# A change to a kernel

A Trainium2 kernel in Tile. Each change is traced through the code before it is run; then its result is given, and at the end why.

## The inputs

From the reference program:

~~~python
D_MODEL = 1024
BATCH = 1
SEQ = 512
DEPTH = 2
CHUNK = 64
N_META = 16
N_HEADS_A = 8
HEAD_DIM = 64
D_A = N_HEADS_A * HEAD_DIM
N_IDX_HEADS = 8
IDX_DIM = HEAD_DIM
TOPK_MAX = 256
POOL_WINDOWS = (2, 4, 8, 16)
N_POOL_GROUPS = len(POOL_WINDOWS)
D_B = D_MODEL // 2
POOL_GROUP_DIM = D_B // N_POOL_GROUPS
Q_BLOCK = 128
ROPE_THETA = 10000.0
EPS = 1e-6
NEG_INF = -1e30
IN_WIDTHS = (D_A, HEAD_DIM, HEAD_DIM, D_A, D_B, D_B, N_IDX_HEADS * IDX_DIM, IDX_DIM, N_IDX_HEADS, 2 * D_MODEL)
D_IN = sum(IN_WIDTHS)
kernel_name = 'hybrid_dsa_pool_gated_block'
_drawn_inputs = setup_inputs
def setup_inputs(seed: int = 0) -> dict:
    key = jax.random.key(seed)
    ks = jax.random.split(key, 12)
    def nrm(k, shape, scale):
        return scale * jax.random.normal(k, shape, jnp.float32)
    return {
        'x': nrm(ks[0], (BATCH, SEQ, D_MODEL), 1.0),
        'meta_tokens': nrm(ks[1], (N_META, D_MODEL), 1.0),
        'norm_gain': 1.0 + nrm(ks[2], (DEPTH, D_MODEL), 0.05),
        'w_in': nrm(ks[3], (DEPTH, D_MODEL, D_IN), D_MODEL ** -0.5),
        'q_norm_gain': 1.0 + nrm(ks[4], (DEPTH, HEAD_DIM), 0.05),
        'k_norm_gain': 1.0 + nrm(ks[5], (DEPTH, HEAD_DIM), 0.05),
        'pool_w': nrm(ks[6], (DEPTH, N_POOL_GROUPS, POOL_GROUP_DIM, POOL_GROUP_DIM), POOL_GROUP_DIM ** -0.5),
        'pool_b': nrm(ks[7], (DEPTH, D_B), 0.02),
        'pool_scale': 1.0 + nrm(ks[8], (DEPTH, D_B), 0.1),
        'w_branch_a': nrm(ks[9], (DEPTH, D_A, D_MODEL), D_A ** -0.5),
        'w_branch_b': nrm(ks[10], (DEPTH, D_B, D_MODEL), D_B ** -0.5),
        'w_out': nrm(ks[11], (DEPTH, D_MODEL, D_MODEL), D_MODEL ** -0.5),
    }
def setup_inputs(seed=0):
    import zlib
    import numpy as np
    out = dict(_drawn_inputs(seed))
    spreads = {}
    factors = {'q_norm_gain': 8.0, 'k_norm_gain': 8.0, 'pool_b': 6.016}
    for name, (base, spread) in spreads.items():
        noise = np.random.default_rng([zlib.crc32(name.encode()), seed]).standard_normal(out[name].shape)
        drawn = base * np.exp(spread * noise) if base else spread * noise
        out[name] = jnp.asarray(drawn.astype(out[name].dtype))
    for name, factor in factors.items():
        out[name] = (out[name] * factor).astype(out[name].dtype)
    return out
~~~

## The kernel

This version passes the check below. Parts that the changes do not touch are left out, as marked.

~~~python
from collections import deque
from contextlib import ExitStack
import concourse.bass as bass
import concourse.tile as tile
from concourse import mybir
from concourse._compat import with_exitstack
F32 = mybir.dt.float32
F32R = mybir.dt.float32r
# ... lines 9 to 15 stand in the diff
NM = 16
NH = 8
HD = 64
EPS = 1e-6
BIG = 1e30
TAKEN = -3e38
# ... lines 22 to 51 stand in the diff
        chunks += [[(w_rows(w_a[l], c, 512), 0)] for c in (0, 512)]
        chunks += [[(w_rows(w_out[l], c, 256), 0)] for c in (0, 256, 512, 768)]
    W = {"load": 0, "prep": 0, "use": 0}
# ... lines 55 to 69 left out
    def w_prep_enqueue():
# ... lines 71 to 79 left out
        def step(s):
            r = raws[c][s]
            a, b = s * kt // 2, (s + 1) * kt // 2
            act.copy(hi[:, a:b], r)
            dve.tensor_sub(lo[:, a:b], r, f(hi[:, a:b]))
            if s == 1:
                del raws[c]
# ... lines 87 to 95 stand in the diff
        w_prep_enqueue()
        return w
    pend = deque()
    fill = deque()
    count = [0]
    rate = [1]
    def later(fn, n=2):
        pend.append((count[0] + n, fn))
    def pump(n=1):
        for _ in range(n):
            while fill:
                try:
                    next(fill[0])
# ... lines 109 to 116 stand in the diff
        for p in due:
# ... lines 118 to 169 stand in the diff
        gk = tmp.tile([128, 64], F32, tag="gk", name="gk", bufs=1)
        gp.tensor_scalar(gk, gains[:, 1, l], -0.125, None, op0=OP.mult)
        gq = gains[:, 0, l]
        def bc(g):
            return g[:, None, :].to_broadcast([128, 5, 64])
# ... lines 175 to 186 stand in the diff
    HT = {}
    def norm_half(l, hf, rstd):
        a, n = (0, HB) if hf == 0 else (HB, T - HB)
        rb = bank("a")
        for t in ((0, 1, 2) if hf == 0 else (3, 4)):
            s, m = TOK[t]
            pe.transpose(rb[:, s - a:s - a + m], rstd[:m, t:t + 1].to_broadcast([m, 128]), ident[:m, :m])
        hi = one.tile([128, KT, n], F32R, tag=f"h{hf}hi", name=f"h{hf}hi")
        lo = one.tile([128, KT, n], F32R, tag=f"h{hf}lo", name=f"h{hf}lo")
        HT[hf] = (hi, lo)
        for k in range(KT):
            t = tmp.tile([128, HB], F32, tag="tt", name="t", bufs=6)
            dve.scalar_tensor_tensor(t[:, :n], res[:, k, a:a + n], parT[:, l * 8 + k:l * 8 + k + 1], rb[:, :n],
                                     op0=OP.mult, op1=OP.mult)
            act.copy(hi[:, k], t[:, :n])
            (gp if k % 2 else dve).tensor_sub(lo[:, k], t[:, :n], f(hi[:, k]))
    def tok_group(t, w):
        s, m = TOK[t]
        hf = 0 if t <= 2 else 1
        o = s - hf * HB
        hi, lo = HT[hf]
        ps = bank("d")
        for k in range(KT):
            for j, (h, ww) in enumerate(((hi, w[0]), (hi, w[1]), (lo, w[0]))):
                pe.matmul(ps[:m, :256], h[:, k, o:o + m], ww[:, k, :], start=k == 0 and j == 0,
                          stop=k == KT - 1 and j == 2)
        return ps
    def dense(w, mt_, hf, o, n, rhs, kt=KT):
        ps = bank("d")
        hi, lo = rhs
        wh, wl = w
        for k in range(kt):
            lh, ll = wh[:, k, mt_ * 128:(mt_ + 1) * 128], wl[:, k, mt_ * 128:(mt_ + 1) * 128]
            for j, (a, b) in enumerate(((lh, hi), (lh, lo), (ll, hi))):
                pe.matmul(ps[:, :n], a, b[:, k, o:o + n], start=k == 0 and j == 0, stop=k == kt - 1 and j == 2)
        return ps
    def swapped(ap, h):
        return ap.rearrange("p (h a d) -> p h a d", h=h, a=2)[:, :, ::-1, :]
    def kv_post(l, t, ps):
        s, m = TOK[t]
        p2 = ps[:m, :256].rearrange("p (g c) -> p g c", g=2)[:, :, 0:64]
        sq = tmp.tile([128, 64], F32, tag="tt", name="sq", bufs=6)
        ss = small(1, "ss")
        act.activation(sq[:m], ps[:m, 0:64], AF.Square, accum_out=ss[:m])
        rk = small(1, "rk")
        inv_rms(rk[:m], ss[:m], HD)
# ... lines 233 to 261 stand in the diff
        t1 = tmp.tile([128, HB], F32, tag="tt", name="t1", bufs=6)
        t2 = tmp.tile([128, HB], F32, tag="tt", name="t2", bufs=6)
        v1 = t1[:m, :256].rearrange("p (h d) -> p h d", h=4)
        if normed:
            sq = tmp.tile([128, HB], F32, tag="tt", name="sq", bufs=6)
            act.activation(sq[:m, :256], ps[:m, :256], AF.Square)
            ss = small(4, "ss4")
            dve.tensor_reduce(ss[:m], sq[:m, :256].rearrange("p (h d) -> p h d", h=4), axis=AX.X, op=OP.add)
            rq = small(4, "rq")
# ... lines 271 to 277 stand in the diff
        gp.tensor_tensor(t1[:m, :256], t1[:m, :256], t2[:m, :256], op=OP.add)
        if normed:
            dve.tensor_tensor(v1, v1, rq[:m, :, None].to_broadcast([m, 4, 64]), op=OP.mult)
        qs = tmp.tile([128, 4, 128], F32R, tag="P", name="qs", bufs=3)
# ... lines 282 to 302 stand in the diff
                SC[i] = tmp.tile([128, n], F32, tag=f"sc{i}", name=f"sc{i}", bufs=1)
                dve.tensor_scalar(SC[i], r[:, :n], wsg[:, i, 0:1], 0.0, op0=OP.mult, op1=OP.add)
            else:
                dve.scalar_tensor_tensor(SC[i], r[:, :n], wsg[:, i, h:h + 1], SC[i], op0=OP.mult, op1=OP.add)
            yield
        if g == 1:
            dve.memset(SC[i][0:64, n - 64:n], -BIG)
    def topk_steps(tiles):
        for rnd in range(16):
# ... lines 312 to 321 stand in the diff
            dve.tensor_scalar(SC[i], SC[i], TAKEN, BIG, op0=OP.not_equal, op1=OP.mult)
            if i == 0:
                dve.memset(SC[0][0:64, n - 64:n], BIG)
# ... lines 325 to 416 stand in the diff
            tp = bank("d" if k % 2 else "a")
            for t in ts_:
                s, m = TOK[t]
# ... lines 420 to 454 stand in the diff
                    dst = qm[:, 4 * g:4 * g + 4, :]
                else:
# ... lines 457 to 468 stand in the diff
            for mi in range(2):
                j = 2 * c + mi
                for hf, a, n, o in halves:
                    ps = dense(w, mi, hf, o, n, HT[hf])
                    th = tmp.tile([128, HB], F32, tag="tt", name="th", bufs=6)
# ... lines 474 to 479 stand in the diff
        mlo = one.tile([128, 4, T], F32R, tag="Alo", name="mlo")
        def mix(j, u, pj, l=l, pw=pw, sb=sb, mhi=mhi, mlo=mlo, halves=halves):
            for hf, a, n, o in halves:
                ps = bank("a")
                pe.matmul(ps[:, :n], pw[:, j, :], pj[:, 16 + a:16 + a + n], start=True, stop=True)
                b = parT[:, 16 + 4 * l + j:17 + 4 * l + j]
                s = psc[:, 4 * l + j:4 * l + j + 1]
                d = sb[:, j, a:a + n]
                dve.scalar_tensor_tensor(d, ps[:, :n], b, d, op0=OP.add, op1=OP.mult)
# ... lines 489 to 499 stand in the diff
                    act.copy(u[:, 16 + a:16 + a + n], ps[:, :n])
                    group_done()
                cur, spare = u, None
# ... lines 503 to 509 stand in the diff
                wnd = float(2 << j)
# ... lines 511 to 517 stand in the diff
            for mi in range(2):
                j = j0 + mi
                if dst is None:
                    ta[j] = tmp.tile([128, T], F32, tag="B", name="ta", bufs=9)
                for hf, a, n, o in halves:
                    ps = dense(w, mi, hf, o, n, HT[hf])
# ... lines 524 to 548 stand in the diff
            w = chunk()
            for mi in range(4):
                j = 4 * c + mi
                for hf, a, n, o in halves:
                    ps = dense(w, mi, hf, a, n, (mhi, mlo), kt=4)
                    d = zb[:, j, a:a + n]
# ... lines 555 to 569 stand in the diff
            Z[hf] = (one.tile([128, KT, nn], F32R, tag=f"h{hf}hi", name=f"z{hf}hi"),
                     one.tile([128, KT, nn], F32R, tag=f"h{hf}lo", name=f"z{hf}lo"))
        for c in range(2):
            w = chunk()
            for mi in range(4):
                j = 4 * c + mi
                for hf, a, n, o in halves:
                    ps = dense(w, mi, hf, a, n, (ahi, alo), kt=4)
                    d = ta[j][:, a:a + n]
                    dve.scalar_tensor_tensor(d, d, 1.0, ps[:, :n], op0=OP.add, op1=OP.mult)
                    dve.tensor_add(d, d, zb[:, j, a:a + n])
                    act.copy(Z[hf][0][:, j, o:o + n], d)
# ... lines 582 to 608 stand in the diff
                    pe.matmul(sp[:m, t:t + 1], sq[:, s:s + m], ones, start=True, stop=True)
# ... lines 610 to 616 stand in the diff
                for t in range(1, 5):
                    s, m = TOK[t]
                    hf = 0 if t <= 2 else 1
                    o = s - hf * HB
                    tp = bank("a")
                    for b in range(2):
                        pe.transpose(tp[:, b * 128:(b + 1) * 128], res[:, 2 * c + b, s:s + 128], ident)
                    rt = tmp.tile([128, HB], F32, tag="tt", name="rt", bufs=6)
                    act.copy(rt[:, :256], tp[:, :256])
                    hi, lo = Z[hf]
                    ps = bank("d")
                    for k in range(KT):
                        for jj, (h, ww) in enumerate(((hi, w[0]), (hi, w[1]), (lo, w[0]))):
                            pe.matmul(ps[:, :256], h[:, k, o:o + m], ww[:, k, :], start=k == 0 and jj == 0,
                                      stop=k == KT - 1 and jj == 2)
                    ot = tmp.tile([128, HB], F32, tag="tt", name="ot", bufs=6)
# ... lines 633 to 640 stand in the diff
    0x3dcccccd, 0x3d99940d, 0x3d6655c2, 0x3d2cba15, 0x3d0186e3, 0x3cc2434f, 0x3c91ad39, 0x3c5a7bf2,
    0x3c23d70a, 0x3bf5b9b0, 0x3bb8449c, 0x3b8a2e77, 0x3b4f3e38, 0x3b1b690d, 0x3ae91528, 0x3aaec98e,
    0x3a83126f, 0x3a44948c, 0x3a136a16, 0x39dd1725, 0x39a5cb60, 0x3978a815, 0x393a7753, 0x390bd472]
def _tables():
    import numpy as np
    inv = np.array(_INV_FREQ, np.uint32).view(np.float32)
    ang = (np.arange(T, dtype=np.float32)[:, None] * inv[None, :]).astype(np.float64)
# ... lines 648 to 661 stand in the diff
    import concourse.bacc as bacc
# ... lines 663 to 669 stand in the diff
    args.append(nc.dram_tensor("out_0_dram", _OUT, F32, kind="ExternalOutput").ap())
    with tile.TileContext(nc) as tc:
        tile_block(tc, *args)
    r = run_bass_kernel_spmd(nc, [arrays], core_ids=[0])
    return r.results[0]["out_0_dram"]
~~~

## The check

Each version is built for the chip and then run in the instruction-level simulator with its race detector on. The run must end, and the outputs must be finite and agree with the reference within bounds. A version can fail by a data race, a semaphore race, a deadlock, NaN or inf, wrong values, a read of memory that it has not written, or a refusal by the build. The simulator fills memory that was never written with NaN and refuses most reads of bytes that still belong to an earlier tile. Tile gives a tile its slot at its first write; tiles of one tag take their slots in the order in which the code first writes them, while other ready work may be reordered; a deadlock over slots is found when the kernel is built.

## Change 1, to the kernel above

~~~diff
--- before.py
+++ after.py
@@ -9,7 +9,8 @@
 AF = mybir.ActivationFunctionType
 OP = mybir.AluOpType
 AX = mybir.AxisListType
-MANUAL = True
+def mark(label):
+    pass
 D = 1024
 KT = D // 128
 T = 528
@@ -22,30 +23,35 @@
 IDX_SCALE = (NH ** -0.5) * (HD ** -0.5)
 TOK = [(0, 16), (16, 128), (144, 128), (272, 128), (400, 128)]
 HB = 272
+NCOL = 968
+LB = 6
+LAG = 1
+R_TOPK = 1.0
+S_TOPK = 2
+R_ATT = 1.15
 NK = [144, 272, 400, 528]
 KPARTS = [[(0, 272)], [(0, 272)], [(0, 400)], [(0, 272), (272, 256)]]
 @with_exitstack
-def tile_block(ctx: ExitStack, tc: tile.TileContext, x, meta, norm_g, w_in, qn_g, kn_g, pool_w, pool_b, pool_s,
-               w_a, w_b, w_out, c_tab, out):
+def tile_block(ctx: ExitStack, tc: tile.TileContext, x, meta, w_in, pool_w, w_a, w_b, w_out, rows, hgain, c_tab, out):
     nc = tc.nc
     pe, act, dve, gp = nc.tensor, nc.scalar, nc.vector, nc.gpsimd
     one = ctx.enter_context(tc.tile_pool(name="one", bufs=1))
     wpool = ctx.enter_context(tc.tile_pool(name="wpool", bufs=2))
     tmp = ctx.enter_context(tc.tile_pool(name="tmp", bufs=2))
     psum = ctx.enter_context(tc.tile_pool(name="psum", bufs=4, space=bass.MemoryType.PSUM))
-    if MANUAL:
-        ctx.enter_context(tc.manual_schedule())
+    ctx.enter_context(tc.manual_schedule(engines={mybir.EngineType.PE}))
     def f(ap):
         return ap.bitcast(F32)
-    def bank(tag):
-        return psum.tile([128, 512], F32, tag=tag, name=tag)
+    BANKS = {"d": 3, "a": 4, "v": 1}
+    def bank(tag, dt=F32):
+        return psum.tile([128, 512], dt, tag=tag, name=tag, bufs=BANKS[tag])
     def w_rows(w, c0, cols):
         return w.rearrange("(k p) e -> p k e", p=128)[:, :, c0:c0 + cols]
     chunks = []
     for l in range(2):
         wi = w_rows(w_in[l], 0, w_in.shape[2])
         chunks.append([(wi[:, :, 512:640], 0), (wi[:, :, 2688:2816], 128)])
-        order = [2176, 2432, 0, 256, 1664, 1920, 1152, 1408, 3784, 640, 896, 4040, 4296, 4552]
+        order = [2176, 2432, 1664, 1920, 1408, 1152, 0, 640, 896, 256, 3784, 4040, 4296, 4552]
         chunks += [[(wi[:, :, c:c + 256], 0)] for c in order]
         chunks += [[(w_rows(w_b[l], c, 512), 0)] for c in (0, 512)]
         chunks += [[(wi[:, :, c:c + 256], 0)] for c in (2760, 3016, 3272, 3528)]
@@ -87,9 +93,11 @@
                 w_load()
         prep_q.append(lambda: step(0))
         prep_q.append(lambda: step(1))
-    def chunk():
+    def flush_prep():
         while prep_q:
             prep_q.popleft()()
+    def chunk():
+        flush_prep()
         c = W["use"]
         W["use"] += 1
         w = ready.pop(c)
@@ -109,8 +117,17 @@
                     break
                 except StopIteration:
                     fill.popleft()
+    credit = [0.0]
+    anchors = deque()
+    def last_dve():
+        for ins in reversed(nc.cur_bb.bb.instructions):
+            if ins.engine == mybir.EngineType.DVE:
+                return ins
     def group_done():
         count[0] += 1
+        anchors.append(last_dve())
+        if len(anchors) > LAG + 1:
+            anchors.popleft()
         if prep_q:
             prep_q.popleft()()
         due = [p for p in pend if p[0] <= count[0]]
@@ -118,52 +135,61 @@
             pend.remove(p)
         for p in due:
             p[1]()
-        pump(rate[0])
+        credit[0] += rate[0]
+        n = int(credit[0])
+        credit[0] -= n
+        pump(n)
     def flush():
         while pend:
             pend.popleft()[1]()
     def drain():
         while fill:
             pump()
-    consts = one.tile([128, 832], F32, name="consts")
+    warm = one.tile([128, 1], F32, name="warm")
+    ones = one.tile([128, 1], F32, name="ones")
+    dve.memset(ones, 1.0)
+    act.activation(warm, ones, AF.Exp)
+    consts = one.tile([128, NCOL], F32, name="consts")
     par = one.tile([32, 128], F32, name="par")
     gains = one.tile([128, 2, 2, 64], F32, name="gains")
     xt = one.tile([128, 4, D], F32, tag="C", name="xt")
     mt = one.tile([16, D], F32, tag="Alo", name="mt")
-    nc.scalar.dma_start(mt, meta)
-    for t in range(2):
-        nc.scalar.dma_start(xt[:, t, :], x[0, t * 128:(t + 1) * 128, :])
-    nc.sync.dma_start(consts[:, :128], c_tab[:, :128])
+    dma = nc.sync.dma_start
+    dma(consts[:, :328], c_tab[:, :328])
+    dma(mt, meta)
+    dma(xt[:, 0, :], x[0, 0:128, :])
+    dma(par, rows)
+    dma(xt[:, 1, :], x[0, 128:256, :])
     w_load()
     for t in range(2, 4):
-        nc.scalar.dma_start(xt[:, t, :], x[0, t * 128:(t + 1) * 128, :])
-    gp.dma_start(par[0:16], norm_g.rearrange("l (k p) -> (l k) p", p=128))
-    gp.dma_start(par[16:24], pool_b.rearrange("l (k p) -> (l k) p", p=128))
-    gp.dma_start(par[24:32], pool_s.rearrange("l (k p) -> (l k) p", p=128))
-    gp.dma_start(consts[:, 128:], c_tab[:, 128:])
-    gp.dma_start(gains[:, 0], bass.AP(tensor=qn_g.tensor, offset=qn_g.offset, ap=[[0, 128], [64, 2], [1, 64]]))
-    gp.dma_start(gains[:, 1], bass.AP(tensor=kn_g.tensor, offset=kn_g.offset, ap=[[0, 128], [64, 2], [1, 64]]))
+        dma(xt[:, t, :], x[0, t * 128:(t + 1) * 128, :])
+    dma(consts[:, 328:], c_tab[:, 328:])
+    dma(gains, bass.AP(tensor=hgain.tensor, offset=hgain.offset, ap=[[0, 128], [128, 2], [64, 2], [1, 64]]))
     w_load()
     ident = consts[:, 0:128]
-    ctab = consts[:, 128:448].rearrange("p (t d) -> p t d", t=5)
-    stab = consts[:, 448:768].rearrange("p (t d) -> p t d", t=5)
-    rect = consts[:, 768:832].rearrange("p (g c) -> p g c", g=4)
-    ones = one.tile([128, 1], F32, name="ones")
-    dve.memset(ones, 1.0)
+    rect = consts[:, 128:192].rearrange("p (g c) -> p g c", g=4)
+    repl = consts[:16, 192:320]
+    hmask = consts[:, 320:328]
+    ctab = consts[:, 328:648].rearrange("p (t d) -> p t d", t=5)
+    stab = consts[:, 648:968].rearrange("p (t d) -> p t d", t=5)
+    identr = one.tile([128, 128], F32R, name="identr")
+    act.copy(identr, ident)
     mhalf = one.tile([128, 1], F32, name="mhalf")
     dve.memset(mhalf, -0.5)
     parT = one.tile([128, 32], F32, name="parT")
     psc = one.tile([128, 8], F32, name="psc")
     res = one.tile([128, KT, T], F32, name="res")
-    KK = one.tile([128, 4, T], F32R, name="KK")
+    KK = one.tile([128, 2, T], F32R, name="KK")
+    KI = {}
     V = one.tile([128, 4, 64], F32, name="V")
     VM = one.tile([16, 64], F32, name="VM")
     wab = one.tile([128, 4, NH], F32, name="wab")
     wsg = one.tile([128, 4, NH], F32, name="wsg")
     Cq = one.tile([128, 5, 64], F32, name="Cq")
     Sq = one.tile([128, 5, 64], F32, name="Sq")
-    CK = one.tile([128, 5, 2, 64], F32, name="CK")
-    SK = one.tile([128, 5, 2, 64], F32, name="SK")
+    Ck = one.tile([128, 5, 64], F32, name="Ck")
+    Sk = one.tile([128, 5, 64], F32, name="Sk")
+    BV = one.tile([128, 4, 2, 64], F32, name="BV")
     def small(n, name):
         return tmp.tile([128, n], F32, tag=f"sm{n}", name=name, bufs=6)
     def tables(l):
@@ -175,12 +201,9 @@
         def sw(g):
             return g.rearrange("p (a d) -> p a d", a=2)[:, None, ::-1, :].to_broadcast([128, 5, 2, 32])
         s4 = stab.rearrange("p t (a d) -> p t a d", a=2)
-        gp.tensor_tensor(CK[:, :, 0, :], ctab, bc(gk), op=OP.mult)
-        gp.tensor_tensor(SK[:, :, 0, :].rearrange("p t (a d) -> p t a d", a=2), s4, sw(gk), op=OP.mult)
-        gp.tensor_copy(CK[:, :, 1, :], ctab)
-        gp.tensor_copy(SK[:, :, 1, :], stab)
-        gp.tensor_tensor(Cq, ctab, bc(gq), op=OP.mult)
-        gp.tensor_tensor(Sq.rearrange("p t (a d) -> p t a d", a=2), s4, sw(gq), op=OP.mult)
+        for tab, g, w in ((Ck, gk, Sk), (Cq, gq, Sq)):
+            gp.tensor_tensor(tab, ctab, bc(g), op=OP.mult)
+            gp.tensor_tensor(w.rearrange("p t (a d) -> p t a d", a=2), s4, sw(g), op=OP.mult)
     def inv_rms(o, i, n):
         gp.tensor_scalar(o, i, 1.0 / n, EPS, op0=OP.mult, op1=OP.add)
         gp.tensor_tensor(o, o, mhalf[:o.shape[0], :1].to_broadcast(list(o.shape)), op=OP.pow)
@@ -233,29 +256,38 @@
         t1 = tmp.tile([128, HB], F32, tag="tt", name="t1", bufs=6)
         t2 = tmp.tile([128, HB], F32, tag="tt", name="t2", bufs=6)
         v1 = t1[:m, :128].rearrange("p (g d) -> p g d", g=2)
-        dve.tensor_tensor(v1, p2, CK[:m, t], op=OP.mult)
-        dve.tensor_tensor(t2[:m, :128].rearrange("p (g a d) -> p g a d", g=2, a=2),
-                          p2.rearrange("p g (a d) -> p g a d", a=2)[:, :, ::-1, :],
-                          SK[:m, t].rearrange("p g (a d) -> p g a d", a=2), op=OP.mult)
+        for g, (C, S) in enumerate(((Ck, Sk), (ctab, stab))):
+            dve.tensor_tensor(v1[:, g], p2[:, g], C[:m, t], op=OP.mult)
+            dve.tensor_tensor(t2[:m, 64 * g:64 * g + 64].rearrange("p (a d) -> p a d", a=2),
+                              p2[:, g].rearrange("p (a d) -> p a d", a=2)[:, ::-1, :],
+                              S[:m, t].rearrange("p (a d) -> p a d", a=2), op=OP.mult)
         if t:
-            act.copy(V[:, t - 1, :], ps[:, 64:128])
+            act.activation(V[:, t - 1, :], ps[:, 64:128], AF.Copy, scale=0.5)
             act.activation(wab[:, t - 1], ps[:, 192:200], AF.Abs, scale=IDX_SCALE)
             act.activation(wsg[:, t - 1], ps[:, 192:200], AF.Sign)
         else:
-            act.copy(VM, ps[:m, 64:128])
+            act.activation(VM, ps[:m, 64:128], AF.Copy, scale=0.5)
+            def meta_values():
+                rp = bank("a")
+                pe.matmul(rp[:, :64], repl, VM, start=True, stop=True)
+                for h in range(NH):
+                    dve.tensor_scalar(BV[:, h // 2, h % 2, :], rp[:, :64], hmask[:, h:h + 1], None, op0=OP.mult)
+            later(meta_values, 3)
         dve.tensor_add(t1[:m, :128], t1[:m, :128], t2[:m, :128])
         dve.tensor_scalar(t1[:m, :64], t1[:m, :64], rk[:m], None, op0=OP.mult)
         ks = tmp.tile([128, 4, 128], F32R, tag="P", name="ks", bufs=3)
         k4 = ks[:m].rearrange("p (g a) (b d) -> p g a b d", g=2, b=2)
         b1 = v1[:, :, None, :].to_broadcast([m, 2, 2, 64])
-        dve.tensor_copy(k4[:, :, 0], b1)
+        act.copy(k4[:, :, 0], b1)
         dve.tensor_sub(k4[:, :, 1], b1, f(k4[:, :, 0]))
         def trans():
-            tp = bank("a")
+            tp = bank("a", F32R)
             for j in range(4):
-                pe.transpose(tp[:, j * 128:j * 128 + m], f(ks[:m, j, :]), ident[:m, :m])
-            act.copy(KK[:, :, s:s + m], tp.rearrange("p (j c) -> p j c", j=4)[:, :, :m])
-        later(trans)
+                pe.transpose(tp[:, j * 128:j * 128 + m], ks[:m, j, :], identr[:m, :m])
+            t4 = f(tp).rearrange("p (g j c) -> p g j c", g=2, j=2)
+            act.copy(KK[:, :, s:s + m], t4[:, 0, :, :m])
+            act.copy(KI[0][:, :, s:s + m], t4[:, 1, :, :m])
+        later(trans, 4)
     def q_post(t, ps, normed, dst):
         s, m = TOK[t]
         p3 = ps[:m, :256].rearrange("p (h d) -> p h d", h=4)
@@ -271,7 +303,7 @@
             inv_rms(rq[:m], ss[:m], HD)
             C, S = Cq[:m, t], Sq[:m, t]
         else:
-            C, S = CK[:m, t, 1], SK[:m, t, 1]
+            C, S = ctab[:m, t], stab[:m, t]
         dve.tensor_tensor(v1, p3, C[:, None, :].to_broadcast([m, 4, 64]), op=OP.mult)
         dve.tensor_tensor(t2[:m, :256].rearrange("p (h a d) -> p h a d", h=4, a=2), swapped(ps[:m, :256], 4),
                           S.rearrange("p (a d) -> p a d", a=2)[:, None, :, :].to_broadcast([m, 4, 2, 32]), op=OP.mult)
@@ -282,21 +314,21 @@
         act.copy(qs[:m, :, 0:64], v1)
         dve.tensor_sub(qs[:m, :, 64:128], v1, f(qs[:m, :, 0:64]))
         def trans():
-            tp = bank("a")
+            tp = bank("a", F32R)
             for h in range(4):
-                pe.transpose(tp[:, h * 128:h * 128 + m], f(qs[:m, h, :]), ident[:m, :m])
-            act.copy(dst, tp.rearrange("p (h c) -> p h c", h=4)[:, :, :m])
-        later(trans)
+                pe.transpose(tp[:, h * 128:h * 128 + m], qs[:m, h, :], identr[:m, :m])
+            act.copy(dst, f(tp).rearrange("p (h c) -> p h c", h=4)[:, :, :m])
+        later(trans, 4)
     SC = {}
     def index_steps(i, g, qS):
         n = NK[i]
         for hh in range(4):
             h = 4 * g + hh
-            r = tmp.tile([128, 544], F32, tag="L", name="r", bufs=5)
+            r = tmp.tile([128, 544], F32, tag="L", name="r", bufs=LB)
             for o, w in KPARTS[i]:
                 ps = bank("a")
-                pe.matmul(ps[:, :w], qS[:, hh, :], KK[:, 2, o:o + w], start=True, stop=False)
-                pe.matmul(ps[:, :w], qS[:, hh, :], KK[:, 3, o:o + w], start=False, stop=True)
+                pe.matmul(ps[:, :w], qS[:, hh, :], KI[0][:, 0, o:o + w], start=True, stop=False)
+                pe.matmul(ps[:, :w], qS[:, hh, :], KI[0][:, 1, o:o + w], start=False, stop=True)
                 e = min(w, n - o)
                 act.activation(r[:, o:o + e], ps[:, :e], AF.Relu, scale=wab[:, i, h:h + 1])
             if h == 0:
@@ -312,10 +344,12 @@
             m8 = {}
             for i in tiles:
                 m8[i] = small(8, "m8")
-                dve.max(m8[i], SC[i])
+                with tc.issue_after(anchors[0]):
+                    dve.max(m8[i], SC[i])
             yield
             for i in tiles:
-                dve.match_replace(SC[i], m8[i], SC[i], TAKEN)
+                with tc.issue_after(anchors[0]):
+                    dve.match_replace(SC[i], m8[i], SC[i], TAKEN)
             yield
         for i in tiles:
             n = NK[i]
@@ -325,92 +359,129 @@
         yield
     QS = {}
     SIL = {}
-    def attn_steps(i, g):
-        n = NK[i]
-        qS = QS[i, g]
-        L, mn, sm, rs = [], small(4, "mn"), small(4, "sm"), small(4, "rs")
-        for hh in range(4):
-            lt = tmp.tile([128, 544], F32, tag="L", name="lt", bufs=5)
-            L.append(lt)
-            for pi, (o, w) in enumerate(KPARTS[i]):
-                ps = bank("a")
-                pe.matmul(ps[:, :w], qS[:, hh, :], KK[:, 0, o:o + w], start=True, stop=False)
-                pe.matmul(ps[:, :w], qS[:, hh, :], KK[:, 1, o:o + w], start=False, stop=True)
-                e = min(w, n - o)
-                dve.tensor_tensor_reduce(lt[:, o:o + e], ps[:, :e], SC[i][:, o:o + e], 1.0,
-                                         3e38 if pi == 0 else mn[:, hh:hh + 1], op0=OP.add, op1=OP.min,
-                                         accum_out=mn[:, hh:hh + 1])
-            act.activation(lt[:, :n], lt[:, :n], AF.Exp, scale=-1.0, bias=mn[:, hh:hh + 1],
-                           accum_out=sm[:, hh:hh + 1])
+    split_q = []
+    def attention():
+        st, pvs, pms = {}, {}, {}
+        def logits(u):
+            i, j = divmod(u, 4)
+            n = NK[i]
+            mn, sm, rs = small(2, "mn"), small(2, "sm"), small(2, "rs")
+            if j == 0:
+                pms[i] = tmp.tile([128, NH, 16], F32, tag="pm", name="pm")
+            L = []
+            for hh in range(2):
+                h = 2 * j + hh
+                qS = QS[i, h // 4][:, h % 4, :]
+                lt = tmp.tile([128, 544], F32, tag="L", name="lt", bufs=LB)
+                L.append(lt)
+                for pi, (o, w) in enumerate(KPARTS[i]):
+                    ps = bank("a")
+                    pe.matmul(ps[:, :w], qS, KK[:, 0, o:o + w], start=True, stop=False)
+                    pe.matmul(ps[:, :w], qS, KK[:, 1, o:o + w], start=False, stop=True)
+                    e = min(w, n - o)
+                    dve.tensor_tensor_reduce(lt[:, o:o + e], ps[:, :e], SC[i][:, o:o + e], 1.0,
+                                             3e38 if pi == 0 else mn[:, hh:hh + 1], op0=OP.add, op1=OP.min,
+                                             accum_out=mn[:, hh:hh + 1])
+                act.activation(lt[:, :n], lt[:, :n], AF.Exp, scale=-1.0, bias=mn[:, hh:hh + 1],
+                               accum_out=sm[:, hh:hh + 1])
+            dve.reciprocal(rs, sm)
+            for hh in range(2):
+                act.activation(L[hh][:, 16:n], L[hh][:, 16:n], AF.Copy, scale=rs[:, hh:hh + 1])
+                dve.tensor_scalar(pms[i][:, 2 * j + hh, :], L[hh][:, 0:16], rs[:, hh:hh + 1], None, op0=OP.mult)
+            st[u] = L
+        def turn(u):
+            i = u // 4
+            L = st[u]
+            pts = []
+            for b0 in range(1, i + 2, 2):
+                bs = [b for b in (b0, b0 + 1) if b <= i + 1]
+                tp = bank("a")
+                for x_, b in enumerate(bs):
+                    for p in range(2):
+                        c = (2 * x_ + p) * 128
+                        pe.transpose(tp[:, c:c + 128], L[p][:, TOK[b][0]:TOK[b][0] + 128], ident)
+                pt = tmp.tile([128, 4, 128], F32, tag="P", name="pt", bufs=3)
+                act.copy(pt[:, :2 * len(bs)], tp[:, :256 * len(bs)].rearrange("p (a c) -> p a c", c=128))
+                pts.append((bs, pt))
+            st[u] = pts
+        def values(u):
+            i, j = divmod(u, 4)
+            if j == 0:
+                pvs[i] = bank("v")
+            for bs, pt in st.pop(u):
+                for x_, b in enumerate(bs):
+                    for p in range(2):
+                        pe.matmul(pvs[i][64 * p:64 * p + 64, j * 128:(j + 1) * 128], V[:, b - 1, :],
+                                  pt[:, 2 * x_ + p, :], start=j == 0 and b == 1, stop=False, skip_group_check=True)
+        def meta_turn(i):
+            tp = bank("a")
+            pe.transpose(tp[:, :128], pms[i].rearrange("p h c -> p (h c)"), ident)
+            pt = tmp.tile([128, 128], F32, tag="ptm", name="ptm", bufs=1)
+            act.copy(pt, tp[:, :128])
+            pms[i] = pt
+        def meta_values(i):
+            for j in range(4):
+                pe.matmul(pvs[i][:, j * 128:(j + 1) * 128], BV[:, j].rearrange("p a d -> p (a d)"), pms[i],
+                          start=False, stop=True, skip_group_check=True)
+            s = TOK[i + 1][0]
+            dst = SIL["a"][:, :, s:s + 128]
+            dve.tensor_tensor(dst, pvs[i].rearrange("p (a c) -> p a c", a=4), dst, op=OP.mult)
+            split_q.append((s, 128))
+        for u in range(-2, 17):
+            if u + 2 < 16:
+                logits(u + 2)
+            if u >= 1:
+                values(u - 1)
+                if u % 4 == 0:
+                    meta_values(u // 4 - 1)
             yield
-        dve.reciprocal(rs, sm)
-        for hh in range(4):
-            dve.tensor_scalar(L[hh][:, :n], L[hh][:, :n], rs[:, hh:hh + 1], 0.5, op0=OP.mult, op1=OP.mult)
-        yield
-        pv = bank("a")
-        prev = None
-        def pvmm(b, pt):
-            k = 16 if b == 0 else 128
-            for p in range(2):
-                pe.matmul(pv[64 * p:64 * p + 64, :256], VM if b == 0 else V[:, b - 1, :],
-                          pt[:k, p].rearrange("p a c -> p (a c)"), start=b == 0, stop=b == i + 1)
-        for b in range(i + 2):
-            s, m = TOK[b]
-            tp = bank("a")
-            for hh in range(4):
-                c = (hh % 2) * 2 + hh // 2
-                pe.transpose(tp[:m, c * 128:(c + 1) * 128], L[hh][:, s:s + m], ident)
-            pt = tmp.tile([128, 2, 2, 128], F32, tag="P", name="pt", bufs=3)
-            src = tp[:m].rearrange("p (a b c) -> p a b c", a=2, b=2)
-            if b % 2:
-                act.copy(pt[:m], src)
-            else:
-                dve.tensor_copy(pt[:m], src)
-            if prev:
-                pvmm(*prev)
-            prev = (b, pt)
+            if 0 <= u < 16:
+                turn(u)
+                if u % 4 == 3:
+                    meta_turn(u // 4)
             yield
-        pvmm(*prev)
-        s = TOK[i + 1][0]
-        dst = SIL["a"][:, 2 * g:2 * g + 2, s:s + 128]
-        dve.tensor_tensor(dst, pv[:, :256].rearrange("p (a c) -> p a c", a=2), dst, op=OP.mult)
-        yield
     def meta_attn(qm):
         ps = bank("a")
         q = qm.rearrange("p h c -> p (h c)")
         pe.matmul(ps[:, :16], q, KK[:, 0, 0:16], start=True, stop=False)
         pe.matmul(ps[:, :16], q, KK[:, 1, 0:16], start=False, stop=True)
         mn, sm = small(1, "mmn"), small(1, "msm")
-        lt = tmp.tile([128, 544], F32, tag="L", name="lt", bufs=5)
+        lt = tmp.tile([128, 544], F32, tag="L", name="lt", bufs=LB)
         dve.tensor_reduce(mn, ps[:, :16], axis=AX.X, op=OP.min)
         act.activation(lt[:, :16], ps[:, :16], AF.Exp, scale=-1.0, bias=mn, accum_out=sm)
         yield
         rs = small(1, "mrs")
         dve.reciprocal(rs, sm)
-        dve.tensor_scalar(lt[:, :16], lt[:, :16], rs, 0.5, op0=OP.mult, op1=OP.mult)
+        dve.tensor_scalar(lt[:, :16], lt[:, :16], rs, None, op0=OP.mult)
         yield
         tp = bank("a")
         pe.transpose(tp[:16, :128], lt[:, :16], ident)
         pt = tmp.tile([128, 4, 2, 16], F32, tag="P", name="pt", bufs=3)
         dve.tensor_copy(pt[:16], tp[:16, :128].rearrange("p (a b c) -> p a b c", a=4, b=2))
         yield
-        pv = bank("a")
+        pv = bank("v")
         for p in range(2):
             pe.matmul(pv[64 * p:64 * p + 64, :64], VM, pt[:16, :, p, :], start=True, stop=True)
         dst = SIL["a"][:, :, 0:16]
         dve.tensor_tensor(dst, pv[:, :64].rearrange("p (a c) -> p a c", a=4), dst, op=OP.mult)
+        split_q.append((0, 16))
         yield
     ss0 = one.tile([128, 5], F32, name="ss0")
     rstd = one.tile([128, 5], F32, name="rstd0")
     dve.memset(ss0, 1.0)
     junk = one.tile([128, D], F32, tag="Ahi", name="junk")
+    junk2 = one.tile([128, D], F32, tag="D", name="junk2")
     def x_half(hf):
         a, n = (0, HB) if hf == 0 else (HB, T - HB)
         ts_ = (0, 1, 2) if hf == 0 else (3, 4)
         for t in ts_:
             s, m = TOK[t]
             src = mt if t == 0 else xt[:, t - 1, :]
-            act.activation(junk[:m], src, AF.Square, accum_out=ss0[:m, t:t + 1])
+            if t:
+                act.activation(junk[:m], src, AF.Square, accum_out=ss0[:m, t:t + 1])
+            else:
+                dve.scalar_tensor_tensor(junk2[:m], src, 1.0, src, op0=OP.mult, op1=OP.mult,
+                                         accum_out=ss0[:m, t:t + 1])
         c = slice(0, 3) if hf == 0 else slice(3, 5)
         inv_rms(rstd[:, c], ss0[:, c], D)
         for k in range(KT):
@@ -420,35 +491,51 @@
                 src = mt if t == 0 else xt[:, t - 1, :]
                 pe.transpose(tp[:, s - a:s - a + m], src[:, k * 128:(k + 1) * 128], ident[:m, :m])
             (act.copy if k % 2 else dve.tensor_copy)(res[:, k, a:a + n], tp[:, :n])
+    mark("start")
     tp = bank("a")
     pe.transpose(tp[:, :32], par, ident[:32, :32])
     dve.tensor_copy(parT, tp[:, :32])
     dve.tensor_scalar(psc, parT[:, 24:32], 0.5, None, op0=OP.mult)
-    tables(0)
     w_prep_enqueue()
     x_half(0)
+    flush_prep()
     norm_half(0, 0, rstd)
-    x_half(1)
-    norm_half(0, 1, rstd)
+    def second_half():
+        x_half(1)
+        tables(0)
+        norm_half(0, 1, rstd)
+    hooks = {2: second_half}
     for l in range(2):
         full = [(0, 0, HB, 0), (1, HB, T - HB, 0)]
         halves = full if l == 0 else [(0, 16, HB - 16, 16), (1, HB, T - HB, 0)]
+        mark(f"{l}kv")
+        wk = chunk()
+        flush_prep()
         w = chunk()
-        rate[0] = 1
-        for t in range(5):
-            kv_post(l, t, tok_group(t, w))
+        KI[0] = one.tile([128, 2, T], F32R, tag="C", name="KI")
+        rate[0] = 3
+        def index_queries(t, g, w):
+            qi = tmp.tile([128, 4, 128], F32R, tag="B", name="qi", bufs=9)
+            q_post(t, tok_group(t, w), False, qi)
+            later(lambda: fill.append(index_steps(t - 1, g, qi)), 5)
+        for e, (what, t) in enumerate((("k", 0), ("k", 1), ("k", 2), ("q", 1), ("q", 2), ("k", 3), ("k", 4),
+                                       ("q", 3), ("q", 4))):
+            if e in hooks:
+                hooks[e]()
+            if what == "k":
+                kv_post(l, t, tok_group(t, wk))
+            else:
+                index_queries(t, 0, w)
             group_done()
-        rate[0] = 3
-        for g in range(2):
-            w = chunk()
-            for t in range(1, 5):
-                qi = tmp.tile([128, 4, 128], F32R, tag="B", name="qi", bufs=9)
-                q_post(t, tok_group(t, w), False, qi)
-                later(lambda i=t - 1, g=g, qi=qi: fill.append(index_steps(i, g, qi)), 3)
-                group_done()
+        mark(f"{l}qidx")
+        w = chunk()
+        for t in range(1, 5):
+            index_queries(t, 1, w)
+            group_done()
         if l == 0:
             qm = one.tile([128, NH, 16], F32R, name="qm")
-        for g in range(2):
+        def queries(g):
+            mark(f"{l}q")
             w = chunk()
             for t in range(0 if l == 0 else 1, 5):
                 if t == 0:
@@ -457,12 +544,7 @@
                     dst = QS[t - 1, g] = tmp.tile([128, 4, 128], F32R, tag="B", name="qq", bufs=9)
                 q_post(t, tok_group(t, w), True, dst)
                 group_done()
-        flush()
-        if l == 0:
-            tables(1)
-        drain()
-        rate[0] = 2
-        fill.append(topk_steps([0, 1, 2, 3]))
+        mark(f"{l}gate_b")
         sb = one.tile([128, 4, T], F32, tag="D", name="silb")
         for c in range(2):
             w = chunk()
@@ -474,6 +556,7 @@
                     act.activation(th[:, :n], ps[:, :n], AF.Tanh, scale=0.5)
                     dve.scalar_tensor_tensor(sb[:, j, a:a + n], th[:, :n], 1.0, ps[:, :n], op0=OP.add, op1=OP.mult)
                     group_done()
+        mark(f"{l}u_b")
         pw = one.tile([128, 4, 128], F32, tag="pw", name="pw")
         nc.sync.dma_start(pw, pool_w[l].rearrange("g c d -> c g d"))
         mhi = one.tile([128, 4, T], F32R, tag="Ahi", name="mhi")
@@ -489,11 +572,15 @@
                 act.activation(mhi[:, j, a:a + n], d, AF.Copy, scale=s)
                 dve.scalar_tensor_tensor(mlo[:, j, a:a + n], d, s, f(mhi[:, j, a:a + n]), op0=OP.mult,
                                          op1=OP.subtract)
-        for c in range(2):
+        drain()
+        rate[0] = R_TOPK
+        fill.append(topk_steps([0, 1]))
+        fill.append(topk_steps([2, 3]))
+        for c in (1, 0):
             w = chunk()
-            for mi in range(2):
+            for mi in (1, 0):
                 j = 2 * c + mi
-                u = tmp.tile([128, 544], F32, tag="L", name="u", bufs=5)
+                u = tmp.tile([128, 544], F32, tag="L", name="u", bufs=LB)
                 gp.memset(u[:, 0:16], 0.0)
                 for hf, a, n, o in full:
                     ps = dense(w, mi, hf, o, n, HT[hf])
@@ -503,7 +590,7 @@
                 for e in range(j + 1):
                     d = 1 << e
                     lo_ = 2 * d - 1
-                    nxt = spare if spare is not None else tmp.tile([128, 544], F32, tag="L", name="us", bufs=5)
+                    nxt = spare if spare is not None else tmp.tile([128, 544], F32, tag="L", name="us", bufs=LB)
                     gp.tensor_tensor(nxt[:, lo_:544], cur[:, lo_:544], cur[:, lo_ - d:544 - d], op=OP.add)
                     spare = cur if cur is not u else None
                     cur = nxt
@@ -511,7 +598,25 @@
                 gp.tensor_tensor(cur[:, 16:32], cur[:, 16:32], rect[:, j, :], op=OP.mult)
                 dve.scalar_tensor_tensor(cur[:, 16:544], cur[:, 16:544], 1.0 / wnd, u[:, 16:544], op0=OP.mult,
                                          op1=OP.subtract)
-                later(lambda j=j, u=u, cur=cur: mix(j, u, cur), 3)
+                later(lambda j=j, u=u, cur=cur: mix(j, u, cur), 4)
+        queries(0)
+        mark(f"{l}gate_a")
+        sa = one.tile([128, 4, T], F32, tag="D", name="sila")
+        SIL["a"] = sa
+        for c in range(2):
+            w = chunk()
+            for mi in range(2):
+                j = 2 * c + mi
+                for hf, a, n, o in halves:
+                    ps = dense(w, mi, hf, o, n, HT[hf])
+                    th = tmp.tile([128, HB], F32, tag="tt", name="th", bufs=6)
+                    act.activation(th[:, :n], ps[:, :n], AF.Tanh, scale=0.5)
+                    dve.scalar_tensor_tensor(sa[:, j, a:a + n], th[:, :n], 1.0, ps[:, :n], op0=OP.add, op1=OP.mult)
+                    group_done()
+        queries(1)
+        if l == 0:
+            tables(1)
+        mark(f"{l}mergeb")
         zb = one.tile([128, KT, T], F32, tag="C", name="zb")
         ta = {}
         def merge(w, j0, dst):
@@ -524,25 +629,26 @@
                     act.activation(ta[j][:, a:a + n] if dst is None else dst[:, j, a:a + n], ps[:, :n], AF.Tanh,
                                    scale=0.5)
                     group_done()
-        merge(chunk(), 0, zb)
-        flush()
-        sa = one.tile([128, 4, T], F32, tag="D", name="sila")
-        SIL["a"] = sa
-        for c in range(2):
-            w = chunk()
-            for mi in range(2):
-                j = 2 * c + mi
-                for hf, a, n, o in halves:
-                    ps = dense(w, mi, hf, o, n, HT[hf])
-                    th = tmp.tile([128, HB], F32, tag="tt", name="th", bufs=6)
-                    act.activation(th[:, :n], ps[:, :n], AF.Tanh, scale=0.5)
-                    dve.scalar_tensor_tensor(sa[:, j, a:a + n], th[:, :n], 1.0, ps[:, :n], op0=OP.add, op1=OP.mult)
-                    group_done()
-        if l == 0:
-            fill.append(meta_attn(qm))
-        for i in range(4):
-            for g in range(2):
-                fill.append(attn_steps(i, g))
+        w = chunk()
+        merge(w, 0, zb)
+        sel = list(fill)
+        fill.clear()
+        def both():
+            att = attention()
+            if l == 0:
+                yield from meta_attn(qm)
+            todo = sel
+            for _ in att:
+                for _ in range(S_TOPK):
+                    while todo:
+                        try:
+                            next(todo[0])
+                            break
+                        except StopIteration:
+                            todo.pop(0)
+                yield
+        fill.append(both())
+        rate[0] = R_ATT
         for c in range(1, 4):
             merge(chunk(), 2 * c, zb)
         for c in range(2):
@@ -555,15 +661,20 @@
                     dve.scalar_tensor_tensor(d, d, 1.0, ps[:, :n], op0=OP.add, op1=OP.mult)
                     if hf:
                         group_done()
+        ahi = one.tile([128, 4, T], F32R, tag="Ahi", name="ahi")
+        alo = one.tile([128, 4, T], F32R, tag="Alo", name="alo")
+        def splits():
+            while split_q:
+                a, n = split_q.pop(0)
+                act.copy(ahi[:, :, a:a + n], sa[:, :, a:a + n])
+                dve.tensor_sub(alo[:, :, a:a + n], sa[:, :, a:a + n], f(ahi[:, :, a:a + n]))
+        mark(f"{l}mergea")
         for c in range(4):
             merge(chunk(), 2 * c, None)
+            splits()
         drain()
-        ahi = one.tile([128, 4, T], F32R, tag="Ahi", name="ahi")
-        alo = one.tile([128, 4, T], F32R, tag="Alo", name="alo")
-        for hf, a, n, o in halves:
-            for j in range(4):
-                act.copy(ahi[:, j, a:a + n], sa[:, j, a:a + n])
-                dve.tensor_sub(alo[:, j, a:a + n], sa[:, j, a:a + n], f(ahi[:, j, a:a + n]))
+        splits()
+        mark(f"{l}y_a")
         Z = {}
         for hf, a, n, o in halves:
             nn = HB if hf == 0 else T - HB
@@ -582,27 +693,25 @@
                     gp.tensor_sub(Z[hf][1][:, j, o:o + n], d, f(Z[hf][0][:, j, o:o + n]))
                     if hf:
                         group_done()
+        mark(f"{l}w_out")
         if l == 0:
-            sq = tmp.tile([128, 544], F32, tag="L", name="sqs", bufs=5)
+            sq = tmp.tile([128, 544], F32, tag="L", name="sqs", bufs=LB)
             rstd = one.tile([128, 5], F32, name="rstd1")
             mm = one.tile([128, 5], F32, name="msq")
             dve.memset(mm, 1.0)
-            for c in range(4):
-                w = chunk()
-                for mi in range(2):
-                    j = 2 * c + mi
-                    for hf, a, n, o in halves:
-                        ps = dense(w, mi, hf, o, n, Z[hf])
-                        d = res[:, j, a:a + n]
-                        dve.scalar_tensor_tensor(d, ps[:, :n], 0.5, d, op0=OP.mult, op1=OP.add)
-                        if j == 0:
-                            act.activation(sq[:, a:a + n], d, AF.Square)
-                        else:
-                            t = tmp.tile([128, HB], F32, tag="tt", name="tq", bufs=6)
-                            act.activation(t[:, :n], d, AF.Square)
-                            gp.tensor_tensor(sq[:, a:a + n], sq[:, a:a + n], t[:, :n], op=OP.add)
-                        group_done()
-            for hf in range(2):
+            def out_group(w, mi, j, halves):
+                for hf, a, n, o in halves:
+                    ps = dense(w, mi, hf, o, n, Z[hf])
+                    d = res[:, j, a:a + n]
+                    dve.scalar_tensor_tensor(d, ps[:, :n], 0.5, d, op0=OP.mult, op1=OP.add)
+                    if j == 0:
+                        act.activation(sq[:, a:a + n], d, AF.Square)
+                    else:
+                        t = tmp.tile([128, HB], F32, tag="tt", name="tq", bufs=6)
+                        act.activation(t[:, :n], d, AF.Square)
+                        gp.tensor_tensor(sq[:, a:a + n], sq[:, a:a + n], t[:, :n], op=OP.add)
+                    group_done()
+            def stats(hf):
                 sp = bank("a")
                 for t in ((0, 1, 2) if hf == 0 else (3, 4)):
                     s, m = TOK[t]
@@ -610,7 +719,21 @@
                     dve.tensor_copy(mm[:m, t:t + 1], sp[:m, t:t + 1])
                 c = slice(0, 3) if hf == 0 else slice(3, 5)
                 inv_rms(rstd[:, c], mm[:, c], D)
-                norm_half(1, hf, rstd)
+            for c in range(2):
+                w = chunk()
+                for mi in range(2):
+                    out_group(w, mi, 2 * c + mi, halves)
+            w2 = chunk()
+            flush_prep()
+            w3 = chunk()
+            for hs in (halves[:1], halves[1:]):
+                for c, w in ((2, w2), (3, w3)):
+                    for mi in range(2):
+                        out_group(w, mi, 2 * c + mi, hs)
+                if hs[0][0] == 0:
+                    later(lambda: stats(0), 1)
+                    later(lambda: norm_half(1, 0, rstd), 2)
+            hooks = {1: lambda: stats(1), 2: lambda: norm_half(1, 1, rstd)}
         else:
             for c in range(4):
                 w = chunk()
@@ -633,8 +756,7 @@
                     dve.scalar_tensor_tensor(ot[:, :256], ps[:, :256], 0.5, rt[:, :256], op0=OP.mult, op1=OP.add)
                     nc.sync.dma_start(out[0, s - 16:s + 112, c * 256:(c + 1) * 256], ot[:, :256])
                     group_done()
-_INS = ['x', 'meta_tokens', 'norm_gain', 'w_in', 'q_norm_gain', 'k_norm_gain', 'pool_w', 'pool_b', 'pool_scale',
-        'w_branch_a', 'w_branch_b', 'w_out']
+_INS = ['x', 'meta_tokens', 'w_in', 'pool_w', 'w_branch_a', 'w_branch_b', 'w_out']
 _OUT = (1, 512, 1024)
 _INV_FREQ = [
     0x3f800000, 0x3f3ff911, 0x3f0ff59a, 0x3ed7e89b, 0x3ea1e89b, 0x3e72d423, 0x3e361887, 0x3e088d77,
@@ -648,14 +770,16 @@
     cos, sin = np.cos(ang), np.sin(ang)
     c = np.concatenate([cos, cos], axis=1)
     s = np.concatenate([-sin, sin], axis=1)
-    tab = np.zeros((128, 832), np.float32)
+    tab = np.zeros((128, NCOL), np.float32)
     tab[:, :128] = np.eye(128)
-    for t, (a, n) in enumerate(TOK):
-        tab[:n, 128 + 64 * t:192 + 64 * t] = c[a:a + n]
-        tab[:n, 448 + 64 * t:512 + 64 * t] = s[a:a + n]
     for g in range(4):
         w = 2 << g
-        tab[:, 768 + 16 * g:784 + 16 * g] = w / np.minimum(np.arange(1, 17), w)
+        tab[:, 128 + 16 * g:144 + 16 * g] = w / np.minimum(np.arange(1, 17), w)
+    tab[:16, 192:320] = np.tile(np.eye(16), (1, 8))
+    tab[:, 320:328] = np.repeat(np.eye(8), 16, axis=0)
+    for t, (a, n) in enumerate(TOK):
+        tab[:n, 328 + 64 * t:392 + 64 * t] = c[a:a + n]
+        tab[:n, 648 + 64 * t:712 + 64 * t] = s[a:a + n]
     return tab
 def kernel(**inputs):
     import numpy as np
@@ -663,7 +787,10 @@
     from concourse.bass_utils import run_bass_kernel_spmd
     nc = bacc.Bacc("TRN2", target_bir_lowering=False, num_devices=1)
     arrays, args = {}, []
-    given = [(name, np.ascontiguousarray(inputs[name])) for name in _INS] + [("tables", _tables())]
+    given = [(name, np.ascontiguousarray(inputs[name])) for name in _INS]
+    rows = [np.asarray(inputs[n]).reshape(-1, 128) for n in ('norm_gain', 'pool_b', 'pool_scale')]
+    heads = [np.asarray(inputs[n]).reshape(-1) for n in ('q_norm_gain', 'k_norm_gain')]
+    given += [("rows", np.concatenate(rows)), ("head_gains", np.concatenate(heads)), ("tables", _tables())]
     for name, a in given:
         arrays[f"in_{name}_dram"] = a
         args.append(nc.dram_tensor(f"in_{name}_dram", a.shape, mybir.dt.from_np(a.dtype), kind="ExternalInput").ap())
~~~

### Trace

1. The hunks, in order.
- Header: `MANUAL` becomes an empty `mark`.
- Setup: `manual_schedule` covers PE only; banks become d 3, a 4, v 1; the column order of `w_in` chunks changes.
- `flush_prep` is split out of `chunk`; `group_done` records DVE anchors and a fractional pump credit.
- Loads: all on `nc.sync`, with packed `rows` and `hgain`; `consts` has 968 columns, plus `identr`, `BV`, `KI` (tag C), `KK` [128,2,T], and `Ck`/`Sk` for `CK`/`SK`.
- `tables(l)` writes `Ck, Sk, Cq, Sq` on gp.
- `kv_post`: V and VM scaled by 0.5, `meta_values` builds `BV`, F32R transposes, `trans` delayed by 4.
- `q_post`, `index_steps`, `topk_steps`: new tables, `KI`, LB=6, issue edges.
- Attention is one generator over 16 (tile, head pair) units, with one "v" bank.
- Startup: `tables(0)` leaves its place and goes into `second_half`, run from `hooks`.
- Layer loop: k and index-query groups interleave; u_b, queries, gate_a and merges are reordered; splits become incremental.
- `w_out`: `stats` and `norm_half` become hooks for layer 1. Host tables and arguments follow.

2. PSUM space. Before, two tags with 4 banks each made 8. Now 3+4+1 = 8, and each `[128, 512]` 4-byte tile is 2 KiB, one bank. The count fits.

3. Chunk order. Offsets are q 0, k 512, v 576, gate a 640, u_b 1152, gate b 1664, index q 2176, index k 2688, weights 2752, merge gates 2760. After the kv chunk the list gives 2176, 2432 (index), 1664, 1920 (gate b), 1408, 1152, 0, 640, 896, 256, 3784 and on. The loop `for c in (1, 0)` takes 1408 as c=1, so j=3,2, then 1152 as c=0. `queries(0)` takes 0, gate_a 640 and 896, `queries(1)` 256. Every chunk meets its user.

4. Packed inputs. `rows` has 16+8+8 = 32 rows of 128, filling `par`. `hgain` is 128 q values then 128 k values; steps 128, 64, 1 give `gains[:, 0, l]` and `gains[:, 1, l]`. Columns 128:192 are rect, 192:320 repl, 320:328 hmask, 328:648 cos, 648:968 sin, as sliced.

5. Who writes `Ck` and `Sk` before their first read? The old code called `tables(0)` before `x_half(0)`. That call is removed, and the new one is in
`def second_half(): x_half(1); tables(0); norm_half(0, 1, rstd)`
registered as `hooks = {2: second_half}`. The loop runs `if e in hooks: hooks[e]()` before each group.
- e=0, ("k",0): no hook. `kv_post(0, 0, ...)` runs `dve.tensor_tensor(v1[:, g], p2[:, g], C[:m, t], op=OP.mult)` with g=0, C=Ck, m=16, t=0. It also reads `Sk[:16, 0]`.
- e=1, ("k",1): no hook again; it reads `Ck[:128, 1]` and `Sk[:128, 1]`.
- e=2: the hook runs, and `gp.tensor_tensor(tab, ctab, bc(g), op=OP.mult)` first writes `Ck`.
So two groups read both tables ahead of their only writer.

6. Could something close this? The only calls to `tables` are the one in `second_half` and `tables(1)` after `queries(1)`. Both tiles are fresh `one.tile` allocations with no memset or DMA. Could a deferral move the read later? These DVE multiplies stand directly in `kv_post`, outside `trans` and `meta_values`, the only two pieces given to `later`. Could Tile reorder the gp write ahead of the read? Dependencies follow the traced accesses, so a later write of the same bytes comes after the earlier read. The index half is safe, since `(ctab, stab)` is loaded by DMA, but the key half is not. Nothing printed closes the suspicion.

7. Consequence. A tile gets its slot at its first write, so at e=0 `Ck` has no contents, and any bytes taken are NaN in the simulator or refused. Through `t1`, `ks` and `KK[:, :, 0:16]` they would reach every attention tile. The first event is the read itself.

8. Do the other hook positions hold? At e=5, `tok_group(3, wk)` uses `HT[1]`, made at e=2. In layer 1, `stats(1)` runs at e=1 and `norm_half(1, 1, rstd)` at e=2, and `tables(1)` was issued in layer 0. Only the layer 0 tables are misplaced.

9. `KI` timing. `trans` runs 4 groups later, so its first write, at count 4, follows `x_half(1)`, which reads the previous tag C tile `xt`. The index step for tile 0 is queued at count 3+5=8; its keys 0..271 come from e=0,1,2, transposed at counts 4, 5, 6. Tile 3 is queued at 13, its last key tile at 10. Order is kept.

10. "v" bank and flags. `values` sets `start=j == 0 and b == 1` for p=0 and p=1, partitions 0–63 and 64–127, separate quadrants. The Trainium skill's PSUM page says the start clears written bits for the whole bank in those quadrants, and a later matmul overwrites where the bit is clear. So j=1..3 start clean, then accumulate. `meta_values(0)` at u=4 follows `values(3)`; `pvs[1]` is first written at u=5. The row pattern h*16+c agrees among `repl`, `hmask` and `pms`.

11. L slots. At iteration u, `logits(u + 2)` brings the live tiles to units u, u+1, u+2, six tiles, and `turn(u)` then reads unit u, freeing two. LB=6 covers it. In u_b, `mix(3)` is due at count 6, inside the second group of j=1, before j=1 takes its `us` tiles.

12. Tag D. `sb` is last read by the mix of j=0, due 4 groups after u_b; `queries(0)` has at least 4 groups, so it is issued before `sila` is written.

13. Left-out lines 55 to 79 hide the weight slots for `wk` and `w` held together; no fault is claimed there.

14. Ranking. The read of `Ck` and `Sk` at e=0 and e=1 occurs on every schedule and precedes attention. NaN in the output would be its consequence. The forecast is a read of memory never written.

Verdict before the run: it reads memory that it has not written, or goes out of bounds (chance of passing: 4 in 100).

### Result

The version read memory that it had not written, or went out of bounds.

~~~text
RuntimeError: Attempt to read data for sbuf tensor Ck_111 (id: 29) accessed memory that's uninitialized
~~~

## Trying a fix

Step 5 found this fault: the message's `Ck_111` is its `Ck`, read at e=0 and e=1 before `second_half` writes it at e=2. The repair must issue `tables(0)` ahead of the layer loop; directly after `norm_half(0, 0, rstd)` keeps the deferred second half.

~~~diff
--- before.py
+++ after.py
@@ -501,7 +501,7 @@
     flush_prep()
     norm_half(0, 0, rstd)
+    tables(0)
     def second_half():
         x_half(1)
-        tables(0)
         norm_half(0, 1, rstd)
     hooks = {2: second_half}
~~~

`tables(0)` now fills `Ck`, `Sk`, `Cq` and `Sq` before the first `kv_post`, and its inputs `gains` and `ctab` are already issued as loads. No tile is added, so space does not change. The layer 1 call stays after `queries(1)`, behind every layer 0 reader. The remaining risk is a second fault that the early stop hid, in the reordered generators or in the shared "v" bank. Chance of passing: 88 in 100.

The patched version gave wrong values.

~~~text
output 0 (1, 512, 1024): relative error 2.312e-01 (under 2e-2 is asked for); farthest at (0, 263, 876): 1.6639432907104492 for -0.3594912886619568
~~~

### A second try, on top of the first

The first fault is gone: the run ends, and the error 2.312e-01 shows another fault that it hid. `topk_steps` needs 33 steps, and only the last turns `SC` into the mask. At `R_TOPK = 1.0`, u_b, `queries(0)`, gate_a, `queries(1)` and the first merge give 8+5+8+5+4 = 30 steps in layer 0 and 28 in layer 1. The first step of `attention()` then runs `logits(0)` on unfinished `SC[0]`. `logits(8)`, at u=6, follows 16 yields and 32 selection steps: 3 or 5 finish tiles 0 and 1, so tiles 2 and 3 lack 4 or 6. `sel = list(fill)` sets this off by handing both over unfinished. A repair must finish the first selection before `both` starts and leave at most 32 steps of the second. Pumping there does both.

~~~diff
--- before.py
+++ after.py
@@ -632,4 +632,6 @@
         w = chunk()
         merge(w, 0, zb)
+        while len(fill) > 1:
+            pump()
         sel = list(fill)
         fill.clear()
~~~

The pump that removes the finished first generator also takes step 1 of the second. The remaining 32 steps fit exactly into the 16 yields before `logits(8)`, so every tile is masked before its first use, in both layers. There is no spare step, but the count comes wholly from printed lines. No tile tag or buffer changes; a slot wait or another wrong value hidden behind this one remains the risk. Chance of passing: 90 in 100.

The patched version passed the check.

The run confirms that both faults are gone in the simulator; the patched version was not run on a chip. The patch cures them and gives up some interleaving: 4 or 6 more selection steps now come before attention. The fit of 32 steps has no spare, so a lower `S_TOPK`, more selection rounds or fewer yields before `logits(8)` need a recount. `R_TOPK` and the number of groups before the hand-over do not: the loop `while len(fill) > 1` pumps until the first selection is finished and step 1 of the second is taken, whatever was done before. The first try's "must issue `tables(0)` ahead of the layer loop" is too strict: ahead of the first `kv_post` is enough. The second try's "must finish the first selection before `both` starts and leave at most 32 steps of the second" is too strict as well: each mask must only be finished before the first `logits` call that reads it. In layer 0 `meta_attn` runs inside `both` before `logits(0)`, and the bound of 32 holds only for `S_TOPK = 2`.

## Why change 1 failed

The deciding rule is the code's own order: a dependency can hold a read behind a write only when the write comes earlier in the code. Before the change, `tables(0)` stood before `x_half(0)`.

The same rule covers the selection. A generator's final write protects its readers only if it is issued before them, and rates and group ends alone decided that here. Before the change, one `topk_steps([0, 1, 2, 3])` was put in `fill` ahead of every `attn_steps`, and `pump` takes only from the front, so each mask was finished first whatever the rate. The change runs selection and attention side by side and dropped that order.

A chip would be harmed by the table fault too: the keys of tokens 0 to 143 would be rotated with whatever bytes lay there. The early reads of `SC` are in the program's own order, so they would give wrong values there as well.

The trace in hindsight. Step 5 decided the first failure, and step 6 closed the escapes. The first result settles the doubt of step 6.

Step 13 rested on left-out lines and claimed nothing. Step 10 and the key order of step 9 lie past the first stop, while the slot questions of steps 9, 11 and 12 were already settled when the kernel was built; the patched version passed with those lines unchanged.

One place went uncounted in the trace: the pace of `topk_steps` against `logits(0)` and `logits(8)`. The second run showed it as wrong values once the table fault was gone. Step 9 made such a count for the index steps, and the same count was due for the masks.

To carry over. When a table's initialisation moves into a hook keyed to a loop index, list everything issued before the hook runs, both the immediate code of the earlier trips and any deferred piece that falls due by then, and check whether it reads the table. When two generators are interleaved by rate, count the steps issued before each read of the other's result.
